# A change to a kernel

A Trainium2 kernel in Tile. Each change is traced through the code before it is run; then its result is given, and at the end why.

## The inputs

From the reference program:

~~~python
D_MODEL = 1024
BATCH = 1
SEQ = 128
DEPTH = 2
DEC_BATCH = 1
DEC_SEQ = 1024
PAST_LEN = 256
GRID_W = 64
N_EVEN = (DEPTH + 1) // 2
N_ODD = DEPTH // 2
HALF = D_MODEL // 2
S5_P = 16
S5_G = HALF // S5_P
S5_N = 64
S5_DT_MIN = 0.001
S5_DT_MAX = 0.1
DA_DK = 64
DA_DV = 2 * DA_DK
DA_HEADS = HALF // DA_DV
ROPE_THETA = 10000.0
ROPE_F = DA_DK // 4
Q_BLOCK = 128
SC_WIDTH = 3
LRU_WIDTH = HALF
LRU_BLOCKS = 8
LRU_BS = LRU_WIDTH // LRU_BLOCKS
LRU_CONV = 4
LRU_C = 8.0
D_FF = 2816
FFN_CONV = 3
AB_IN = 4 * HALF
CD_IN = 3 * HALF + 2 * LRU_WIDTH
EPS = 1e-6
kernel_name = "hybrid_s5_diffattn_shortconv_rglru_dit_step"
~~~

The reference program's inputs, by name, type and shape:

~~~text
x_prompt: float32 [1, 128, 1024]
x_sample: float32 [1, 1024, 1024]
cache_attn_k: float32 [1, 1, 256, 4, 2, 64]
cache_attn_v: float32 [1, 1, 256, 4, 128]
state_s5: float32 [1, 1, 2, 2, 32, 64]
state_rglru: float32 [1, 1, 2, 512]
c: float32 [1, 1024]
c_ctx: float32 [1024]
w_mod: float32 [2, 1024, 6144]
b_mod: float32 [2, 6144]
norm_g: float32 [2, 4, 1024]
w_in_ab: float32 [1, 1024, 2048]
w_out_ab: float32 [1, 1024, 1024]
s5_lam_re: float32 [1, 2, 32, 64]
s5_lam_im: float32 [1, 2, 32, 64]
s5_log_dt: float32 [1, 2, 32]
s5_b: float32 [1, 2, 2, 32, 64, 16]
s5_c: float32 [1, 2, 2, 32, 16, 64]
s5_d: float32 [1, 512]
s5_w_glu: float32 [1, 512, 512]
s5_b_glu: float32 [1, 512]
da_lam: float32 [1, 4, 64]
da_g: float32 [1, 128]
w_in_cd: float32 [1, 1024, 2560]
w_out_cd: float32 [1, 1024, 1024]
sc_conv_w: float32 [1, 3, 512]
lru_conv_w: float32 [1, 4, 512]
lru_conv_b: float32 [1, 512]
lru_w_a: float32 [1, 2, 8, 64, 64]
lru_b_a: float32 [1, 2, 512]
lru_w_x: float32 [1, 2, 8, 64, 64]
lru_b_x: float32 [1, 2, 512]
lru_lam: float32 [1, 2, 512]
ffn_w_up: float32 [2, 1024, 5632]
ffn_conv_w: float32 [2, 3, 5632]
ffn_conv_b: float32 [2, 5632]
ffn_w_down: float32 [2, 2816, 1024]
~~~

## The kernel

This version passes the check below. Parts that the changes do not touch are left out, as marked.

~~~python
import itertools
import math
from contextlib import ExitStack
import numpy as np
import concourse.bass as bass
import concourse.tile as tile
from concourse import mybir
F32 = mybir.dt.float32
F32R = mybir.dt.float32r
AF = mybir.ActivationFunctionType
OP = mybir.AluOpType
AX = mybir.AxisListType
PSUM = bass.MemoryType.PSUM
DRAM = bass.MemoryType.DRAM
T = 1152
TS = 1024
NT = 9
D = 1024
NFB = 22
# ... lines 20 to 27 stand in the diff
    pos = np.stack([(t // 64).astype(np.float32), (t % 64).astype(np.float32)])
    d = np.arange(128) % 64
    ang = pos[d // 32] * inv[d % 16][:, None]
    ang = ang.astype(np.float32)
    sign = np.where((d % 32) // 16 == 0, -1.0, 1.0).astype(np.float32)[:, None]
    rope = np.stack([np.cos(ang), np.sin(ang) * sign]).astype(np.float32)
# ... lines 34 to 44 left out
class K:
    def __init__(self, tc, a, o, ctx):
        self.tc, self.nc, self.a, self.o = tc, tc.nc, a, o
        self.P = lambda name, bufs, **kw: tc.tile_pool(name=name, bufs=bufs, **({} if kw.get("space") == DRAM else {"reuse_waits": "tile"}), **kw)
        self.dram = {}
        self.lastw, self.wdma = None, []
        P = lambda name, bufs, **kw: ctx.enter_context(self.P(name, bufs, **kw))
        self.dr = P("dr", 1, space=DRAM)
        self.cst = P("cst", 1)
        self._n = 0
    def nm(self, s="t"):
        self._n += 1
        return f"{s}_{self._n}"
    def scratch(self, name, shape):
        if name not in self.dram:
            self.dram[name] = self.dr.tile(list(shape), F32, name=name)
        return self.dram[name]
    def const(self, shape, name, dt=F32):
        return self.cst.tile(list(shape), dt, name=name)
    def sm(self, shape, name="sm"):
        n = int(np.prod(shape[1:]))
        return self.small.tile(list(shape), F32, tag=f"{name}{n}", name=name)
    def mm3(self, ps, xs, ys, first=True, last=True):
# ... lines 68 to 76 left out
    def split(self, raw, shape, eng=None):
        nc = self.nc
        hi = self.whi.tile(shape, F32R, tag="whi", name=self.nm("whi"))
        nc.scalar.activation(hi, raw, AF.Copy)
        lo = self.w.tile(shape, F32R, tag="w", name=self.nm("wlo"))
        (eng or nc.vector).tensor_tensor(lo, raw, f(hi), op=OP.subtract)
        return hi, lo
    def split_w(self, src, shape, eng=None):
        raw = self.wr.tile(shape, F32, tag="wr", name=self.nm("wr"))
# ... lines 86 to 90 left out
        return self.split(raw, shape, eng)
    def wcol(self, w, c0):
        return self.split_w(w[:, c0:c0 + 128].rearrange("(k p) c -> p k c", p=128), [128, 8, 128])
    def setup(self):
        nc, a = self.nc, self.a
        self.misc = self.const([128, 290], "misc")
        nc.sync.dma_start(self.misc, a["c_misc"])
        self.id = self.misc[:, 0:128]
        self.eye16 = self.misc[0:16, 128:144]
        self.sgn = self.misc[:, 144:145]
        self.rmask = self.misc[:, 146:290]
        self.mhalf = self.const([128, 1], "mhalf")
        nc.vector.memset(self.mhalf, -0.5)
        self.ones = self.const([128, 1], "ones")
# ... lines 105 to 116 stand in the diff
        v = self.sm([128, m], name + "v")
        nc.gpsimd.tensor_scalar(v[:p], ss, 1.0 / n, EPS, op0=OP.mult, op1=OP.add)
        r = self.sm([128, m], name)
        mh = self.mhalf[:p] if m == 1 else self.mhalf[:p].to_broadcast([p, m])
        nc.gpsimd.tensor_tensor(r[:p], v[:p], mh, op=OP.pow)
        return r[:p]
    def silu_cols(self, psp, tmp):
        nc, a = self.nc, self.a
        raw = tmp.tile([16, 128], F32, name="craw")
        nc.sync.dma_start(raw[0:8], a["c"].rearrange("o (k p) -> (o k) p", p=128))
        nc.sync.dma_start(raw[8:16], a["c_ctx"].rearrange("(k p) -> k p", p=128))
        act = tmp.tile([16, 128], F32, name="cact")
        nc.scalar.activation(act, raw, AF.Silu)
        ps = psp.tile([128, 16], F32, tag="pt", name="silps")
# ... lines 131 to 134 left out
    def finish_row(self, ps, l, j, h0, w, rowp, tag, col=None):
        nc, a = self.nc, self.a
        bufs = {"bufs": 2} if tag == "V" else {}
# ... lines 138 to 140 left out
        nc.vector.tensor_tensor(r, ps, bm, op=OP.add)
# ... lines 142 to 152 left out
            t = psp.tile([128, n, 2], F32, tag="ps", name=self.nm("mct"))
# ... lines 154 to 156 left out
    def rows(self, l, j):
        return self.scratch(f"rows{l}{j}", [2, D])
    def mod_pe(self, l, js, psp, rowp, tag, cols=None):
        nc, a = self.nc, self.a
        for j in js:
            for h in range(2):
                ps = psp.tile([2, 512], F32, tag="ps", name=self.nm("mps"))
                for q in range(4):
                    wt = self.wr.tile([128, 2, 512], F32, tag="wr", name=self.nm("wm"))
# ... lines 166 to 185 left out
    def mod_dve(self, l, j, h0, w, pool, psp, pstag, rowp, tag):
        nc, a = self.nc, self.a
        acc = [pool.tile([128, w], F32, tag="macc", bufs=2, name=self.nm("macc")) for _ in range(2)]
        for k in range(8):
            wt = pool.tile([128, w], F32, tag="mw", bufs=3, name=self.nm("mw"))
# ... lines 191 to 197 left out
        ps = psp.tile([128, w], F32, tag=pstag, name=self.nm("mps"))
        for v in range(2):
            hi = pool.tile([128, w], F32R, tag="mw", bufs=3, name=self.nm("mhi"))
            nc.scalar.activation(hi, acc[v], AF.Copy)
            lo = pool.tile([128, w], F32R, tag="mw", bufs=3, name=self.nm("mlo"))
# ... lines 203 to 206 left out
    def table(self, pool, tag, l, j, v, c0=0, w=D):
        nc = self.nc
        t = pool.tile([128, w], F32, tag=tag, name=self.nm(f"tab{l}{j}{v}_"))
        nc.scalar.dma_start(t, self.rows(l, j)[v:v + 1, c0:c0 + w].to_broadcast([128, w]))
        return t
    def sumsq(self, y, junk, n=""):
        nc = self.nc
        w = D // len(y)
        ss = self.sm([128, len(y)], "ss" + n)
        for i, p in enumerate(y):
            nc.scalar.activation(junk[:, i * w:i * w + w], p, AF.Square, accum_out=ss[:, i:i + 1])
        if len(y) == 2:
            s1 = self.sm([128, 1], "s1" + n)
            nc.vector.tensor_tensor(s1, ss[:, 0:1], ss[:, 1:2], op=OP.add)
            return s1
        return ss
    def post(self, x, y, tmp, ga):
        nc = self.nc
        w = D // len(y)
        rs = self.rstd(self.sumsq(y, tmp if self.junk is None else self.junk), D)
        for i, p in enumerate(y):
# ... lines 228 to 251 stand in the diff
        wh, wl = W
        for i0, i1 in ch:
            ps = psp.tile([128, 512], F32, tag=tag, name=self.nm("pps"))
            o = ps[:, :i1 - i0]
            self.mm3(o, [(wh[:, k, :], wl[:, k, :]) for k in range(8)],
                     [(hh[:, k, i0:i1], hl[:, k, i0:i1]) for k in range(8)])
            use(o, i0, i1)
    def tp(self, shape):
        n = int(np.prod(shape[1:]))
        if self.tpt is None or self.tpo + n > self.STn:
            self.tpt = self.ST.tile([128, self.STn], F32, tag=self.STt, name=self.nm("tp"))
            self.tpo = 0
        v = self.tpt[:shape[0], self.tpo:self.tpo + n]
# ... lines 265 to 268 left out
    def tt(self, a, b, op, out=None, eng=None):
        if out is None:
            out = self.tp(a.shape)
        (eng or self.nc.vector).tensor_tensor(out, a, b, op=op)
        return out
    def mul(self, a, b, out=None):
        return self.tt(a, b, OP.mult, out)
    def add(self, a, b, out=None):
# ... lines 277 to 279 left out
    def ts(self, a, s0, s1=None, op0=OP.mult, op1=OP.add, out=None):
# ... lines 281 to 287 left out
    def expm1(self, x, one=0.0):
# ... lines 289 to 294 left out
        c1 = 0.693359375
# ... lines 296 to 314 left out
        t1 = self.mul(ai, bi)
        t2 = self.mul(ar, bi)
        t3 = self.mul(ai, br)
# ... lines 318 to 326 left out
        C = lambda shape, name: self.s5c.tile(list(shape), F32, name=name)
        def cols(dst, src, rows=32):
# ... lines 329 to 351 left out
        c1 = float(np.float32(6.28125))
# ... lines 353 to 359 left out
        sh = self.tp([128, 32])
        nc.scalar.activation(sh, ang, AF.Sin, scale=0.5)
        cm = self.ts(self.mul(sh, sh), -2.0)
        cs = self.ts(cm, 1.0, None, OP.add)
# ... lines 364 to 387 left out
        for _ in range(3):
# ... lines 389 to 402 left out
        self.ts(ui, self.sgn, None, out=self.Li[:, 0])
# ... lines 404 to 422 left out
        lo = slice(64, 128)
        self.ini, self.rin = C([128, 2, 32], "ini"), C([128, 2, 32], "rin")
        nc.vector.tensor_copy(self.ini, self.h0)
        t0, t1, t2, t3 = (self.tp([128, 32]) for _ in range(4))
# ... lines 427 to 434 left out
        ps = psp.tile([16, 32], F32, tag="p5", bufs=2, name="dps")
# ... lines 436 to 438 left out
    def s5_prep(self, b, psp):
        nc, a = self.nc, self.a
        G_ = 4
        g0 = G_ * b
        L = lambda shape, n: self.SL.tile(list(shape), F32, tag="L", name=self.nm(n))
        Q = lambda tag, shape: self.SP.tile(list(shape), F32, tag=tag, bufs={"et": 2, "b": 5, "d": 4}[tag], name=self.nm(tag))
        V, G = nc.vector, nc.gpsimd
        pb = lambda x, w: x[:, :, g0:g0 + G_].rearrange("q i g -> q g i")[:, :, :, None].to_broadcast([128, G_, w, 16])
        E = [L([128, G_, 144], "E") for _ in range(2)]
# ... lines 448 to 483 left out
        cc, bb = (x[:, :, g0 % 8:g0 % 8 + 4] for x in self.ccbb)
        ca = [self.SC.tile([128, G_, 10, 16], F32, tag=f"ca{r}", bufs=2, name=self.nm("ca")) for r in range(2)]
        bc = lambda x, n: x[:, :, None, :].to_broadcast([128, G_, n, 16])
        for r, x0, x1, op in ((0, 0, 1, OP.add), (1, 1, 0, OP.subtract)):
# ... lines 488 to 512 left out
        M = L([128, G_, 128], "M")
        for j in range(8):
            nc.scalar.dma_start(M[j * 16:j * 16 + 16], kt[:, :, (7 - j) * 16:(7 - j) * 16 + 128])
        W = self.SC.tile([128, G_, 2, 128], F32, tag="W", bufs=2, name=self.nm("W"))
        for r, x1, op in ((0, 1, OP.subtract), (1, 0, OP.add)):
# ... lines 518 to 526 left out
    def s5_main(self, b, tabs, psp):
        nc = self.nc
        ca, M, W, E = tabs
        G_ = 4
        g0 = G_ * b
        fb, f0 = divmod(g0, 8)
        S = lambda shape, n: self.ST.tile(list(shape), F32, tag="S", name=self.nm(n))
        V, G = nc.vector, nc.gpsimd
        lo, up = slice(64, 128), slice(0, 64)
        u = self.U[fb][:, f0:f0 + G_]
        R = S([128, G_, 144], "R")
# ... lines 538 to 551 left out
        G.tensor_tensor(x[0], x[0], x[1], op=OP.add)
        V.tensor_tensor(x[2], x[2], x[3], op=OP.subtract)
# ... lines 554 to 594 left out
        V = nc.vector
        fin = self.ST.tile([128, 2, 32], F32, tag="S", name="fin")
        t = self.ST.tile([128, 4, 32], F32, tag="S", name="fint4")
        for sl, m, add0, add1 in ((slice(0, 64), 4, OP.subtract, OP.add), (slice(64, 128), 0, OP.add, OP.subtract)):
# ... lines 599 to 603 left out
        ps = psp.tile([64, 128], F32, tag="p5", bufs=2, name="finps")
# ... lines 605 to 617 left out
        Y, G = {}, {}
        blocks = [(q, k) for q in range(4) for k in range(4)]
        def load(i):
            if i < 16:
                q, k = blocks[i]
                y = tile("y", NY)
                nc.sync.dma_start(y.rearrange("p (j c) -> p j c", j=8), ys[k, :, :, q * 36:q * 36 + 36])
                Y[i] = y.rearrange("p (j c) -> p c j", j=8)
        def split(i):
            if i < 16:
                h, l = G[i] = tile("g", NG, F32R), tile("g", NG, F32R)
                pin(nc.scalar.activation(v(h), Y[i], AF.Copy))
                pin((nc.vector if i >= NG // 2 else nc.gpsimd).tensor_tensor(v(l), Y[i], f(v(h)), op=OP.subtract))
# ... lines 631 to 640 left out
        raws, W = [], []
# ... lines 642 to 699 left out
        sh, sc = cols
# ... lines 701 to 719 left out
            hh = big.tile([128, 8, T], F32R, tag="big", name="hh")
            hl = big.tile([128, 8, T], F32R, tag="big", name="hl")
# ... lines 722 to 744 left out
                u = QT.tile([128, 8, 144], F32, tag="U", bufs=2, name=self.nm("u"))
# ... lines 746 to 776 left out
    def ctx_kv(self, psp):
        nc, a = self.nc, self.a
        QT = self.QT
# ... lines 780 to 783 left out
            ps = psp.tile([128, 2, 128], F32, tag="ps", name=self.nm("ckps"))
            for b in range(2):
                nc.tensor.transpose(ps[:, b], ck[:, b, h * 128:h * 128 + 128], self.id)
            o = QT.tile([128, 2, 256], F32, tag="V", bufs=2, name=self.nm("cko"))
# ... lines 788 to 791 left out
        cv = QT.tile([128, 2, 512], F32, tag="Q", name="cv")
# ... lines 793 to 795 left out
        nc.vector.tensor_tensor(cv, cv, ch, op=OP.subtract)
        for x, y in ((0, ch), (1, cv)):
            nc.sync.dma_start(vh[x, 0:256].rearrange("(b t) e -> t b e", t=128), y)
    def qkv_v(self, hh, hl, psp):
        nc, a = self.nc, self.a
        QT = self.QT
# ... lines 802 to 809 left out
                ps = psp.tile([128, 512], F32, tag="ps", name=self.nm("vps"))
# ... lines 811 to 813 left out
                v = QT.tile([128, 2, 256], F32, tag="V", bufs=2, name=self.nm("v"))
# ... lines 815 to 819 left out
                    v = QT.tile([128, 2, 256], F32, tag="V", bufs=2, name=self.nm("v"))
                    nc.scalar.activation(v[:, 0], ps[:, :256], AF.Copy)
                    nc.sync.dma_start(self.o["o_v"][0, 0].rearrange("t h e -> t (h e)")[:, cs], v[:, 0])
    def qkv_qk(self, hh, hl, psp, fill):
        nc, a = self.nc, self.a
        QT = self.QT
# ... lines 826 to 840 left out
                    tp = psp.tile([128, 128], F32, tag="ps", name=self.nm("nkps"))
                    nc.tensor.transpose(tp, r[:, TS:T], self.id)
                    nk = QT.tile([128, 2, 256], F32, tag="V", bufs=2, name=self.nm("nk"))
# ... lines 844 to 876 left out
    def attn(self):
# ... lines 878 to 880 left out
        with ExitStack() as ctx:
            P = lambda name, bufs, **kw: ctx.enter_context(self.P(name, bufs, **kw))
# ... lines 883 to 934 left out
                A = u.A[m] = psA.tile([128, 1536], F32, tag="A", name=self.nm("sA"))
# ... lines 936 to 970 left out
            def H(u, b, act):
                if b in groups(u):
                    k = min(4, u.n // 128 - b)
                    vh, vl = (x[:, b:b + k, u.i * 128:u.i * 128 + 128] for x in u.w)
                    if act:
                        pin(nc.scalar.activation(vh, u.wf[b][:, :k], AF.Copy))
                    else:
                        pin(nc.vector.tensor_copy(vh, u.wf[b][:, :k]))
                    late = u in us[-2:]
                    pin((nc.vector if late else nc.gpsimd).tensor_tensor(vl, u.wf[b][:, :k], f(vh), op=OP.subtract))
            def sums(u, sp):
                for j, b in enumerate(u.qb):
                    pin(nc.tensor.matmul(sp[:, j:j + 1], o2[u.h][:, b * 128:b * 128 + 128], self.ones, start=True, stop=True))
# ... lines 984 to 1015 left out
                of = osb.tile([128, 258], F32, tag="of", name=self.nm("of"))
# ... lines 1017 to 1064 left out
            S(us[0], 1)
            S(us[1], 0)
            for k in range(N + 3):
                do(M, k, 1)
                do(M, k + 1, 0)
                do(E, k, 1)
# ... lines 1071 to 1077 stand in the diff
                if k == N - 1:
                    hctx[2].close()
                    hctx[0].close()
                    wo = self.mctx.enter_context(self.P("wo", 7, side="right"))
                    raws = self.out_raw(a["w_out_ab"][0], (4, 5, 6, 7, 0, 1, 2, 3), [(wo, "wo", D)])
                    raws = itertools.chain([next(raws) for _ in range(7)], raws)
                    g = lambda n=1: [next(glu, None) for _ in range(n)]
                    self.psG = self.mctx.enter_context(self.P("psG", 4, space=PSUM, side="right"))
                do(W_, k - 1, 0)
                do(T_, k - 1, 4)
                do(C, k, 0)
                do(H, k - 2, 8, False)
                do(C, k, 1)
                do(H, k - 2, 0, False)
# ... lines 1092 to 1118 left out
    def rows_cols(self, srcs, psp, tag, out):
        nc = self.nc
        done = 0
        rows = []
# ... lines 1123 to 1126 left out
            r = self.mid.tile([128, 128], F32, tag="mid", name=self.nm("rows"))
# ... lines 1128 to 1138 left out
    def out_raw(self, w_out, ks, places, prev=None):
        for n, k in enumerate(ks):
            p, t, w = places[n % len(places)]
            raw = [p.tile([128, w], F32, tag=t, name=self.nm("wo")) for _ in range(D // w)]
# ... lines 1143 to 1146 left out
            yield k, raw, w
    def out_split(self, raws, W, sigs=None):
        nc = self.nc
        C = self.C1.tile([128, 8, D], F32R, tag="C1", name=self.nm("Wo"))
        for n, (k, raw, w) in enumerate(raws):
            if k < 4:
                hi, lo = (p.tile([128, D], F32R, tag=t, name=self.nm("wo")) for p, t in ((self.whi, "whi"), (self.w, "w")))
            else:
                hi, lo = C[:, k * 2 - 8], C[:, k * 2 - 7]
            for i, r in enumerate(raw):
                h, l = (x[:, i * w:i * w + w] for x in (hi, lo))
                ins = nc.scalar.activation(h, r, AF.Copy)
                if sigs:
                    self.behind(ins, sigs(n))
# ... lines 1161 to 1167 stand in the diff
        ysc = self.scratch(f"y{l}", [8, 128, T])
        for t in range(NT):
            ts = slice(t * 128, t * 128 + 128)
            if l == 0:
                rb = self.rsb.tile([128, 4, 128], F32, tag="rb", name=self.nm("rb"))
                nc.sync.dma_start(rb, self.scratch("rs", [4, NT, 128])[None, :, t].to_broadcast([128, 4, 128]))
            yr = self.mid.tile([128, 8, 128], F32, tag="mid", name=self.nm("yr"))
            kept = keep if t == 0 else {}
            runs = [slice(s, min([k for k in kept if k > s] + [8])) for s in range(8) if s not in kept and (s == 0 or s - 1 in kept)]
            for s in runs:
                nc.sync.dma_start(yr[:, s], ysc[s, :, ts].rearrange("k p t -> p k t"))
            x = self.mid.tile([128, D], F32, tag="mid", name=self.nm("x"))
            i = nc.sync.dma_start(x, xin(t))
            if t == 0:
                self.behind(i, self.lastw)
            yh, yl = (self.mid.tile([128, 8, 128], F32R, tag="mid", name=self.nm(n)) for n in ("yh", "yl"))
            if l == 0:
                nc.vector.scalar_tensor_tensor(yr[:, 4:8], yr[:, 4:8], self.dag, rb, op0=OP.mult, op1=OP.mult)
            for s, y in [(s, yr[:, s]) for s in runs] + [(k, y[:, ts]) for k, y in kept.items()]:
                nc.scalar.activation(yh[:, s], y, AF.Copy)
                nc.vector.tensor_tensor(yl[:, s], y, f(yh[:, s]), op=OP.subtract)
            ps = [self.ps.tile([128, 512], F32, tag="ps", name=self.nm("ops")) for _ in range(2)]
            groups = [[0, 1, 2], [4, 5, 6], [3, 7]] if l and t < 2 else [range(8)]
            for ks in groups:
                for h in range(2):
                    sl = slice(h * 512, h * 512 + 512)
                    self.mm3(ps[h], [(yh[:, k], yl[:, k]) for k in ks], [[x[:, sl] for x in W[k]] for k in ks],
                             first=ks[0] == 0, last=ks[-1] == 7)
# ... lines 1196 to 1202 stand in the diff
        nc = self.nc
        w_up, w_down = self.a["ffn_w_up"][l], self.a["ffn_w_down"][l]
        cst = self.cvc[l]
        pend = []
        for fb in range(NFB):
            mh = self.mid.tile([128, T], F32R, tag="mid", name=self.nm("mh"))
            ml = self.mid.tile([128, T], F32R, tag="mid", name=self.nm("ml"))
            W = [self.wcol(w_up, b * 128) for b in (fb, NFB + fb)]
            for c, (i0, i1, o0, o1) in enumerate(CHF):
                no = o1 - o0
                g = []
                for s in range(2):
                    b = fb + s * NFB
                    cw = [cst[:, j * 44 + b:j * 44 + b + 1] for j in range(4)]
                    cc = self.cv.tile([128, 386], F32, tag="cv", name=self.nm("cc"))
# ... lines 1218 to 1251 left out
            if back:
                self.mod_piece(*back.pop(0))
        self.down(pend, acc, w_down)
    def down(self, grp, acc, w_down):
        nc = self.nc
        W = [self.split_w(w_down[fb * 128:(fb + 1) * 128, :], [128, D], nc.gpsimd) for _, _, fb in grp]
        for t in range(NT):
            ts = slice(t * 128, t * 128 + 128)
            for h in range(2):
                ps = self.pd.tile([128, 512], F32, tag="pd", name=self.nm("dps"))
                sl = slice(h * 512, h * 512 + 512)
                self.mm3(ps, [(mh[:, ts], ml[:, ts]) for mh, ml, _ in grp], [(wh[:, sl], wl[:, sl]) for wh, wl in W])
                if grp[0][2] == 0:
# ... lines 1265 to 1271 stand in the diff
            x = p.tile([128, D], F32, tag=g, name=self.nm("x"))
            nc.sync.dma_start(x, xin[t * 128:t * 128 + 128])
# ... lines 1274 to 1299 stand in the diff
        z = self.exp(self.ts(ay, -1.0))
        d = self.ts(z, 2.0, None, OP.add)
        self.nc.vector.reciprocal(d, d)
        w = self.mul(z, d)
        w2 = self.mul(w, w)
        p = self.ts(w2, 1.0 / 17, 1.0 / 15)
        for n in range(13, 0, -2):
            p = self.mul(p, w2, p)
            p = self.ts(p, 1.0 / n, None, OP.add, out=p)
        p = self.mul(p, w, p)
        y = self.ts(y, 0.0, 8.0, OP.max, OP.mult)
        p = self.ts(p, 16.0, out=p)
        return self.add(p, y)
    def mixer1(self, hh, hl):
        nc, a = self.nc, self.a
        V, A = nc.vector, nc.scalar
        w = a["w_in_cd"][0]
        cc = self.lruc
# ... lines 1318 to 1320 left out
        M = lambda dt=F32, n="t": self.mid.tile([128, T], dt, tag="mid", name=self.nm(n))
        def tap(out, src, wc, d):
            for s, e in SEG:
                o0, o1 = s + max(0, -d), e - max(0, d)
                V.scalar_tensor_tensor(out[:, o0:o1], src[:, o0 + d:o1 + d], wc, out[:, o0:o1], op0=OP.mult, op1=OP.add)
        keep = {}
# ... lines 1327 to 1329 left out
        def P(c0, use):
            self.proj(self.wcol(w, c0), hh, hl, self.ps, "ps", CH, use)
# ... lines 1332 to 1342 left out
            L = self.C1.tile([128, 6, T], F32, tag="C1", name=self.nm("L"))
# ... lines 1344 to 1395 left out
        ps = self.pt.tile([128, 512], F32, tag="pt", name="lfps")
# ... lines 1397 to 1401 left out
    def lru_consts(self):
# ... lines 1403 to 1411 left out
        self.ts(c8, 0.5, out=self.hc)
        self.ts(c8, -1.0, out=self.nc8)
        self.lfin = self.const([128, 8], "lfin")
    def gate_w(self, j):
        nc, a = self.nc, self.a
        raw = self.wr.tile([128, 4, 128], F32, tag="wr", name=self.nm("lwr"))
        nc.gpsimd.memset(raw, 0.0)
        for d in range(2):
            for s, nme in enumerate(("lru_w_a", "lru_w_x")):
                for q in range(2):
                    nc.scalar.dma_start(raw[q * 64:q * 64 + 64, d * 2 + s, q * 64:q * 64 + 64], a[nme][0, d, j * 2 + q])
        return self.split(raw, [128, 4, 128])
    def phase_c(self, late):
        nc, a = self.nc, self.a
        with ExitStack() as ctx:
# ... lines 1427 to 1435 stand in the diff
                next(glu, None)
# ... lines 1437 to 1463 stand in the diff
                self.ffn(0, hh, hl, acc, back)
            assert not back
            self.junk = P("junk", 1).tile([128, D], F32, name="junk")
            GA = lambda l: [[self.table(self.whi, "whi", l, 5, 0)], [self.table(self.cv, "cv", l, 5, 1, h, 512) for h in (0, 512)]]
# ... lines 1468 to 1484 stand in the diff
            self.silu_cols(p, tmp)
        self.phase_a()
        self.late = ExitStack()
        self.phase_c(self.attn())
_INS = ["x_prompt", "x_sample", "cache_attn_k", "cache_attn_v", "state_s5", "state_rglru", "c", "c_ctx", "w_mod", "b_mod",
        "norm_g", "w_in_ab", "w_out_ab", "s5_lam_re", "s5_lam_im", "s5_log_dt", "s5_b", "s5_c", "s5_d", "s5_w_glu",
        "s5_b_glu", "da_lam", "da_g", "w_in_cd", "w_out_cd", "sc_conv_w", "lru_conv_w", "lru_conv_b", "lru_w_a", "lru_b_a",
        "lru_w_x", "lru_b_x", "lru_lam", "ffn_w_up", "ffn_conv_w", "ffn_conv_b", "ffn_w_down"]
_OUTS = {"o_yp": (1, 128, 1024), "o_ys": (1, 1024, 1024), "o_k": (1, 1, 128, 4, 2, 64), "o_v": (1, 1, 128, 4, 128),
         "o_s5": (1, 1, 2, 2, 32, 64), "o_lru": (1, 1, 2, 512)}
def kernel(**inputs):
    import concourse.bacc as _bacc
    from concourse.bass_utils import run_bass_kernel_spmd as _run
# ... lines 1498 to 1506 left out
    return tuple(r.results[0][n] for n in _OUTS)
~~~

## The check

Each version is built for the chip and then run in the instruction-level simulator with its race detector on. The run must end, and the outputs must be finite and agree with the reference within bounds. A version can fail by a data race, a semaphore race, a deadlock, NaN or inf, wrong values, a read of memory that it has not written, or a refusal by the build. The simulator fills memory that was never written with NaN and refuses most reads of bytes that still belong to an earlier tile. Tile gives a tile its slot at its first write; tiles of one tag take their slots in the order in which the code first writes them, while other ready work may be reordered; a deadlock over slots is found when the kernel is built.

## Change 1, to the kernel above

~~~diff
--- before.py
+++ after.py
@@ -20,8 +20,82 @@
 EPS = 1e-6
 CH = ((0, 384), (384, 768), (768, 1152))
 CHF = ((0, 386, 0, 385), (384, 770, 385, 769), (768, 1152, 769, 1152))
+HT = T // 2
 def f(ap):
     return ap.bitcast(F32)
+def two(ap):
+    return ap.rearrange("p (c j) -> p c j", j=HT // 2)
+class Whole:
+    def __init__(self, hh, hl):
+        self.h = hh, hl
+    def put(self, k, t, q, ps, sc, sh):
+        nc = k.nc
+        h = k.cv.tile([128, 4, 128], F32, tag="cv", name=k.nm("h"))
+        for i in range(4):
+            b = q * 4 + i
+            nc.scalar.activation(h[:, i], ps[:, i], AF.Identity, scale=sc[:, b:b + 1], bias=sh[:, b:b + 1])
+        hv, lv = (x[:, q * 4:q * 4 + 4, t * 128:t * 128 + 128] for x in self.h)
+        nc.vector.tensor_copy(hv, h)
+        nc.gpsimd.tensor_tensor(lv, h, f(hv), op=OP.subtract)
+class Blocks:
+    def __init__(self, k):
+        new = lambda tag, n, dt=F32R: k.big.tile([128, 4, HT], dt, tag=tag, name=k.nm(n))
+        self.raw, self.lo, self.hi = {}, {}, {}
+        self.raw["11"] = new("r11", "b11", F32)
+        for x in ("T1", "T2"):
+            self.lo[x], self.hi[x] = new(x + "l", x + "l"), new(x + "h", x + "h")
+        for x in ("12", "22", "21"):
+            self.raw[x] = new("r" + x, "b" + x, F32)
+    def put(self, k, t, q, ps, sc, sh):
+        nc = k.nc
+        V, G, A = nc.vector, nc.gpsimd, nc.scalar
+        for n in range(2):
+            c0, c1 = max(t * 128, n * HT), min(t * 128 + 128, n * HT + HT)
+            if c0 < c1:
+                for i in range(4):
+                    b = q * 4 + i
+                    A.activation(self.raw["12"[q] + "12"[n]][:, i, c0 - n * HT:c1 - n * HT], ps[:, i, c0 - t * 128:c1 - t * 128],
+                                 AF.Identity, scale=sc[:, b:b + 1], bias=sh[:, b:b + 1])
+        if t * 128 + 128 > HT and q:
+            cs = slice(max(t * 128 - HT, 0), t * 128 + 128 - HT)
+            R = lambda x: self.raw[x][:, :, cs]
+            t1, t2 = (k.cv.tile([128, 4, 128], F32, tag="cv", name=k.nm("t"))[:, :, :cs.stop - cs.start] for _ in range(2))
+            V.tensor_tensor(t1, R("12"), R("11"), op=OP.subtract)
+            V.tensor_tensor(t2, R("22"), t1, op=OP.subtract)
+            for x, s, e in (("T2", t2, V), ("T1", t1, G)):
+                h, l = self.hi[x][:, :, cs], self.lo[x][:, :, cs]
+                A.activation(h, s, AF.Copy)
+                e.tensor_tensor(l, s, f(h), op=OP.subtract)
+    def rest(self, k):
+        nc = k.nc
+        V, G, A = nc.vector, nc.gpsimd, nc.scalar
+        new = lambda n, tag=None: (k.big if tag else k.big2).tile([128, 4, HT], F32R, tag=tag or "big2", name=k.nm(n))
+        def split(x, src, e):
+            for i in range(4):
+                A.activation(self.hi[x][:, i], src[i], AF.Copy)
+                e.tensor_tensor(self.lo[x][:, i], src[i], f(self.hi[x][:, i]), op=OP.subtract)
+        raw = {x: [r[:, i] for i in range(4)] for x, r in self.raw.items()}
+        temp = lambda: [t[:, i] for t in [k.mid.tile([128, 2, HT], F32, tag="cc", bufs=4, name=k.nm("tf")) for _ in range(2)] for i in range(2)]
+        self.hi["11"], self.lo["11"] = new("h11"), new("l11")
+        split("11", raw["11"], V)
+        t3 = temp()
+        for i in range(4):
+            G.tensor_tensor(t3[i], raw["22"][i], raw["12"][i], op=OP.subtract)
+        self.hi["22"], self.lo["22"] = new("h22"), new("l22", "r12")
+        split("22", raw["22"], V)
+        t4 = temp()
+        for i in range(4):
+            V.tensor_tensor(t4[i], raw["21"][i], f(self.hi["T2"][:, i]), op=OP.subtract)
+        self.hi["21"], self.lo["21"] = new("h21", "r22"), new("l21", "r11")
+        split("21", raw["21"], G)
+        self.hi["T3"], self.lo["T3"] = new("T3h"), new("T3l")
+        split("T3", t3, V)
+        for i in range(4):
+            V.tensor_tensor(t4[i], t4[i], f(self.lo["T2"][:, i]), op=OP.subtract)
+        self.hi["T4"], self.lo["T4"] = new("T4h"), new("T4l")
+        split("T4", t4, V)
+    def __getitem__(self, x):
+        return self.hi[x], self.lo[x]
 def host_constants():
     inv = np.float32(10000.0) ** (-np.arange(16, dtype=np.float32) / np.float32(16))
     t = np.arange(TS)
@@ -105,12 +179,6 @@
         nc.vector.memset(self.ones, 1.0)
         self.epsc = self.const([128, 1], "epsc")
         nc.vector.memset(self.epsc, EPS)
-        self.sel = []
-        for v in range(2):
-            s = self.const([128, 128], f"sel{v}", F32R)
-            nc.vector.memset(f(s), 0.0)
-            nc.vector.memset(f(s[:, v:v + 1]), 1.0)
-            self.sel.append(s)
     def rstd(self, ss, n, name="rs"):
         nc = self.nc
         p, m = ss.shape
@@ -228,24 +296,17 @@
             sl = slice(i * w, i * w + w)
             nc.vector.tensor_tensor(tmp[:, sl], p, ga[:, sl], op=OP.mult)
         nc.vector.scalar_tensor_tensor(x, tmp, rs, x, op0=OP.mult, op1=OP.add)
-    def pre(self, t, x, tmp, cols, hh, hl):
+    def pre(self, t, x, tmp, cols, H):
         nc = self.nc
         sc, sh = (c[:, int(t == 8)] for c in cols)
         rs = self.rstd(self.sumsq([x], tmp, "q"), D, "q")
         nc.vector.tensor_scalar(tmp, x, rs, None, op0=OP.mult)
-        ts = slice(t * 128, t * 128 + 128)
         for q in range(2):
             ps = self.pt.tile([128, 4, 128], F32, tag="pt", name=self.nm("tps"))
-            h = self.cv.tile([128, 4, 128], F32, tag="cv", name=self.nm("h"))
             for i in range(4):
                 b = q * 4 + i
                 nc.tensor.transpose(ps[:, i], tmp[:, b * 128:(b + 1) * 128], self.id)
-            for i in range(4):
-                b = q * 4 + i
-                nc.scalar.activation(h[:, i], ps[:, i], AF.Identity, scale=sc[:, b:b + 1], bias=sh[:, b:b + 1])
-            hv = hh[:, q * 4:q * 4 + 4, ts]
-            nc.vector.tensor_copy(hv, h)
-            nc.gpsimd.tensor_tensor(hl[:, q * 4:q * 4 + 4, ts], h, f(hv), op=OP.subtract)
+            H.put(self, t, q, ps, sc, sh)
     def xsrc(self, t):
         return self.a["x_sample"][0, t * 128:(t + 1) * 128, :] if t < 8 else self.a["x_prompt"][0]
     def proj(self, W, hh, hl, psp, tag, ch, use):
@@ -1071,7 +1132,6 @@
                 do(S, k + 1, 1)
                 if us[k + 1:] and us[k + 1].h == 2 and us[k + 1].c == 4:
                     hctx[1].close()
-                    self.rsb = self.late.enter_context(self.P("rsb", 1, side="right"))
                     self.mctx = self.late.enter_context(ExitStack())
                     glu = self.glu(self.mctx.enter_context(self.P("gp", 1, side="right")), pin)
                     next(glu)
@@ -1161,7 +1221,7 @@
                 nc.vector.tensor_tensor(l, r, f(h), op=OP.subtract)
             W[k] = hi, lo
             yield
-    def mixer_out(self, l, W, xin, xout, hh, hl, keep={}):
+    def mixer_out(self, l, W, xin, xout, H, keep={}):
         nc = self.nc
         ga = [self.table(self.C2, "C2", l, 2, 0), self.table(self.whi, "whi", l, 2, 1)]
         cols = self.mod_cols(l, (4, 3), self.nrm, "n", self.pt, "pt", 2)
@@ -1196,7 +1256,7 @@
             tmp = self.nrm.tile([128, D], F32, tag="n", name=self.nm("tmp"))
             self.post(x, ps, tmp, ga[t == 8])
             nc.sync.dma_start(xout[ts], x)
-            self.pre(t, x, tmp, cols, hh, hl)
+            self.pre(t, x, tmp, cols, H)
     def mod_piece(self, l, j, h0, w=256):
         self.mod_dve(l, j, h0, w, self.mp, self.pt, "pt", self.rp, "r")
     def ffn(self, l, hh, hl, acc, back):
@@ -1265,7 +1325,7 @@
                     nc.vector.tensor_copy(acc[t][:, sl], ps)
                 else:
                     nc.vector.tensor_tensor(acc[t][:, sl], acc[t][:, sl], ps, op=OP.add)
-    def ffn_end(self, acc, xin, ga, out=None, xout=None, cols=None, hh=None, hl=None):
+    def ffn_end(self, acc, xin, ga, xout, cols, H):
         nc = self.nc
         for t in range(NT):
             p, g = (self.wr, "wr") if t % 2 else (self.nrm, "n")
@@ -1274,26 +1334,203 @@
             y = acc[t]
             rs = self.rstd(self.sumsq([y], self.junk), D)
             g = ga[t == 8]
-            if out and t == 8:
-                zs = []
-                for i in range(2):
-                    z = self.cv.tile([128, 512], F32, tag="cv", name=self.nm("z"))
-                    nc.vector.tensor_tensor(z, y[:, i * 512:i * 512 + 512], g[0][:, i * 512:i * 512 + 512] if len(g) == 1 else g[i], op=OP.mult)
-                    zs.append(z)
-                for i in range(2):
-                    sl = slice(i * 512, i * 512 + 512)
-                    nc.vector.scalar_tensor_tensor(x[:, sl], zs[i], rs, x[:, sl], op0=OP.mult, op1=OP.add)
-                    nc.sync.dma_start(out(t)[:, i * 512:i * 512 + 512], x[:, i * 512:i * 512 + 512])
-                if out is None:
-                    self.pre(t, x, y, cols, hh, hl)
-                continue
             for i, p in enumerate(g):
                 sl = slice(i * D // len(g), (i + 1) * D // len(g))
                 nc.vector.scalar_tensor_tensor(y[:, sl], y[:, sl], rs, p, op0=OP.mult, op1=OP.mult)
             nc.vector.tensor_tensor(y, y, x, op=OP.add)
-            nc.sync.dma_start(out(t) if out else xout[t * 128:t * 128 + 128], y)
-            if out is None:
-                self.pre(t, y, x, cols, hh, hl)
+            nc.sync.dma_start(xout[t * 128:t * 128 + 128], y)
+            self.pre(t, y, x, cols, H)
+    def pair(self, raw, eng, pool, tag, bufs=None):
+        p = pool.tile([128, 2] + list(raw.shape)[1:], F32R, tag=tag, name=self.nm("wp"), **({"bufs": bufs} if bufs else {}))
+        self.nc.scalar.activation(p[:, 0], raw, AF.Copy)
+        eng.tensor_tensor(p[:, 1], raw, f(p[:, 0]), op=OP.subtract)
+        return p
+    def up(self, l, H, early):
+        nc = self.nc
+        V, G, A = nc.vector, nc.gpsimd, nc.scalar
+        w_up = self.a["ffn_w_up"][l]
+        tt = lambda e, o, x, y, op: e.tensor_tensor(o, x, y, op=op)
+        wt = lambda tag, bufs: self.wr.tile([128, 8, 128], F32, tag=tag, bufs=bufs, name=self.nm("w" + tag))
+        W2 = HT // 2
+        class Fb:
+            pass
+        fbs = [Fb() for _ in range(NFB)]
+        def load(n):
+            u = fbs[n]
+            u.g, u.v = wt("g", 2), wt("v", 2)
+            for r, b in ((u.v, NFB + n), (u.g, n)):
+                nc.sync.dma_start(r, w_up[:, b * 128:b * 128 + 128].rearrange("(k p) c -> p k c", p=128))
+        def sums(n, part):
+            u = fbs[n]
+            if part == 0:
+                u.s = wt("s", 1)
+                u.w = {"11": u.g[:, 0:4], "12": u.g[:, 4:8], "21": u.v[:, 0:4], "22": u.v[:, 4:8], "S1": u.s[:, 0:4], "S2": u.s[:, 4:8]}
+                w = u.w
+                tt(G, w["S1"], w["21"], w["22"], OP.add)
+                tt(G, w["S2"], w["S1"], w["11"], OP.subtract)
+            else:
+                w = u.w
+                tt(G, w["12"], w["12"], w["S2"], OP.subtract)
+                tt(G, w["21"], w["11"], w["21"], OP.subtract)
+        PRODS = (("S2", "T2", "b", G), ("S1", "T1", "e", V), ("11", "11", "a", V), ("S4", "22", "e", G), ("12", "21", "a", V),
+                 ("S3", "T3", "b", V), ("22", "T4", "b", V))
+        def split(n, i):
+            u = fbs[n]
+            if i == 0:
+                u.s = wt("s", 1)
+                w = u.w = {"11": u.g[:, 0:4], "12": u.g[:, 4:8], "21": u.v[:, 0:4], "22": u.v[:, 4:8], "S1": u.s[:, 0:4], "S2": u.s[:, 4:8]}
+                tt(G, w["S1"], w["21"], w["22"], OP.add)
+                tt(G, w["S2"], w["S1"], w["11"], OP.subtract)
+            u.p[i] = self.pair(u.w[PRODS[i][0]], PRODS[i][3], self.wr, "p", 3)
+            if i == 1:
+                w = u.w
+                w["S4"], w["S3"] = w["S2"], w["21"]
+                tt(G, w["S4"], w["12"], w["S2"], OP.subtract)
+                tt(G, w["S3"], w["11"], w["21"], OP.subtract)
+        def prod(n, i):
+            u = fbs[n]
+            _, x, bank, _ = PRODS[i]
+            first = i < 3
+            if first:
+                u.bank[bank] = self.ps.tile([128, 2, 512], F32, tag=bank, bufs=2 if bank == "b" else 1, name=self.nm("s" + bank))
+            ps = u.bank[bank]
+            y = H[x]
+            steps = [(u.p[i][:, w, k], y[j][:, k]) for k in range(4) for w, j in ((0, 0), (0, 1), (1, 0))]
+            for m, (w, z) in enumerate(steps):
+                for c in range(2):
+                    nc.tensor.matmul(ps[:, c, :W2], w, z[:, c * W2:c * W2 + W2], start=first and m == 0, stop=m == len(steps) - 1)
+        def evict(n, i):
+            u = fbs[n]
+            B = lambda x: u.bank[x][:, :, :W2]
+            new = lambda tag, m: self.mid.tile([128, 2, HT], F32, tag=tag, bufs=2, name=self.nm(m))
+            if i == 1:
+                X, U = new("xu", "X"), new("xu", "U")
+                u.x, u.y, u.u2, u.u3 = two(X[:, 0]), two(X[:, 1]), two(U[:, 0]), two(U[:, 1])
+                A.activation(u.y, B("e"), AF.Copy)
+            elif i == 2:
+                A.activation(u.x, B("a"), AF.Copy)
+                tt(V, u.u2, u.x, B("b"), OP.add)
+            elif i == 3:
+                u.C = [new("C", "C")]
+                tt(V, two(u.C[0][:, 1]), u.u2, B("e"), OP.add)
+            elif i == 4:
+                A.activation(two(u.C[0][:, 0]), B("a"), AF.Copy)
+            elif i == 5:
+                tt(V, u.u3, u.x, B("b"), OP.add)
+                u.C.append(new("C", "C"))
+                tt(G, two(u.C[1][:, 1]), u.u3, u.y, OP.add)
+            elif i == 6:
+                tt(V, two(u.C[1][:, 0]), u.x, B("b"), OP.add)
+        order = [(0, i) for i in range(6)]
+        for n in range(1, NFB):
+            order += [(n, 0), (n - 1, 6)] + [(n, i) for i in range(1, 6)]
+        order.append((NFB - 1, 6))
+        for u in fbs:
+            u.p, u.bank = {}, {}
+        load(0)
+        load(1)
+        split(0, 0)
+        split(0, 1)
+        rests = []
+        for m, (n, i) in enumerate(order):
+            if m + 2 < len(order):
+                split(*order[m + 2])
+            prod(n, i)
+            if m == 0:
+                H.rest(self)
+            if i == 5:
+                rests.append(self.up_rest(l, n, fbs[n].C))
+            if rests and next(rests[0], 1):
+                rests.pop(0)
+            evict(n, i)
+            if i == 6 and n + 2 < NFB:
+                load(n + 2)
+            if m == len(order) - 2:
+                early()
+        for r in rests:
+            for _ in r:
+                pass
+    def up_rest(self, l, fb, C):
+        nc = self.nc
+        cst = self.cvc[l]
+        g = []
+        def row(s):
+            b = fb + s * NFB
+            cw = [cst[:, j * 44 + b:j * 44 + b + 1] for j in range(4)]
+            src = C[s].rearrange("p n c -> p (n c)")
+            cc = self.mid.tile([128, T], F32, tag="cc", bufs=4, name=self.nm("cc"))
+            g.append(cc)
+            nc.scalar.activation(cc, src, AF.Identity, bias=cw[3], scale=cw[1])
+            yield
+            for j, d in ((0, -1), (2, 1)):
+                for s0, s1 in ((0, TS), (TS, T)):
+                    o0, o1 = s0 + max(0, -d), s1 - max(0, d)
+                    nc.vector.scalar_tensor_tensor(cc[:, o0:o1], src[:, o0 + d:o1 + d], cw[j], cc[:, o0:o1], op0=OP.mult, op1=OP.add)
+                yield
+        yield from row(0)
+        nc.scalar.activation(g[0], g[0], AF.Gelu_apprx_tanh)
+        yield from row(1)
+        h, m = g
+        nc.vector.tensor_tensor(m, h, m, op=OP.mult)
+        nc.scalar.activation(h.bitcast(F32R), m, AF.Copy)
+        nc.gpsimd.tensor_tensor(m, m, h, op=OP.subtract)
+        for x, y in enumerate((h, m)):
+            nc.sync.dma_start(self.scratch(f"m{l}", [2, NFB, 128, T])[x, fb], y)
+        yield
+    GROUPS = (range(0, 8), range(8, 15), range(15, 22))
+    def down_w(self, l, fb):
+        nc = self.nc
+        raw = self.wrd.tile([128, D], F32, tag="wr", name=self.nm("wr"))
+        nc.sync.dma_start(raw, self.a["ffn_w_down"][l, fb * 128:fb * 128 + 128])
+        pool, tag = (self.wd0, "wd0") if fb < 4 or 15 <= fb < 19 else (self.wd1, "wd1")
+        self.Wd[fb] = self.pair(raw, nc.gpsimd if fb % 2 else nc.vector, pool, tag)
+    def down_rows(self, l, gi, t):
+        m = self.scratch(f"m{l}", [2, NFB, 128, T])
+        fbs = self.GROUPS[gi]
+        mt = self.dm.tile([128, 2, len(fbs), 128], F32R, tag="dm", name=self.nm("mt"))
+        for x in range(2):
+            self.nc.gpsimd.dma_start(mt[:, x], m[x, fbs[0]:fbs[-1] + 1, :, t * 128:t * 128 + 128].rearrange("f p t -> p f t"))
+        return mt
+    def down2(self, l, rows, finish):
+        nc = self.nc
+        W, acc = self.Wd, []
+        todo = list(range(8, NFB))
+        for fb in range(4, 8):
+            self.down_w(l, fb)
+        for gi, fbs in enumerate(self.GROUPS):
+            n = len(fbs)
+            for ts in ((0, 1),) + tuple((t,) for t in range(2, NT)) if gi == 0 else tuple((t,) for t in range(NT)):
+                mts = [rows.pop((gi, t)) if (gi, t) in rows else self.down_rows(l, gi, t) for t in ts]
+                pss = [self.bank2("dps") for _ in ts]
+                for i, fb in enumerate(fbs):
+                    for ps, mt in zip(pss, mts):
+                        for j, (x, y) in enumerate(((0, 0), (1, 0), (0, 1))):
+                            for h in range(2):
+                                nc.tensor.matmul(ps[:, h], mt[:, x, i], W[fb][:, y, h * 512:h * 512 + 512],
+                                                 start=i == 0 and j == 0, stop=i == n - 1 and j == 2)
+                for t, ps in zip(ts, pss):
+                    pv = ps.rearrange("p h c -> p (h c)")
+                    if gi == 0:
+                        acc.append(self.acc.tile([128, D], F32, tag="acc", name=self.nm("acc")))
+                        nc.scalar.activation(acc[t], pv, AF.Copy)
+                    else:
+                        nc.vector.tensor_tensor(acc[t], acc[t], pv, op=OP.add)
+                    if todo and todo[0] < self.GROUPS[min(gi + 1, 2)][-1] + 1:
+                        self.down_w(l, todo.pop(0))
+                    if gi == 2:
+                        finish(t, acc[t], pv)
+    def bank2(self, name):
+        return self.ps.tile([128, 2, 512], F32, tag="ps", name=self.nm(name))
+    def ffn_fin(self, t, y, junk, xin, ga, out):
+        nc = self.nc
+        x = self.wrd.tile([128, D], F32, tag="wr", name=self.nm("x"))
+        nc.sync.dma_start(x, xin)
+        rs = self.rstd(self.sumsq([y], junk), D)
+        for i in range(2):
+            sl = slice(i * 512, i * 512 + 512)
+            nc.vector.scalar_tensor_tensor(y[:, sl], y[:, sl], rs, ga[:, sl], op0=OP.mult, op1=OP.mult)
+            nc.vector.tensor_tensor(y[:, sl], y[:, sl], x[:, sl], op=OP.add)
+            nc.sync.dma_start(out[:, sl], y[:, sl])
     def softplus_c(self, lamc):
         y = self.ts(lamc, -1.0)
         ay = self.tt(y, lamc, OP.max)
@@ -1427,9 +1664,25 @@
             P = lambda name, bufs, **kw: ctx.enter_context(self.P(name, bufs, **kw))
             self.cst = P("cst2", 1)
             self.small = P("smallc", 4)
-            self.A = P("A", 1)
-            self.C1, self.wr, self.w, self.whi, self.C2 = P("C1", 1), P("wr", 2), P("w", 4), P("whi", 5), P("C2", 1)
-            self.cv, self.nrm = P("cv", 4), P("nrm", 2)
+            with ExitStack() as rctx:
+                with ExitStack() as lctx:
+                    rows = self.layers(late, lctx, rctx)
+                P = lambda name, bufs, **kw: rctx.enter_context(self.P(name, bufs, **kw))
+                self.wd1, self.acc = P("wd1", 11), P("acc", 9)
+                self.ps = P("psd", 4, space=PSUM)
+                ga = []
+                def finish(t, y, junk):
+                    if t == 0:
+                        ga.extend(self.table(self.wrd, "wr", 1, 5, v) for v in range(2))
+                    self.ffn_fin(t, y, junk, self.x3[t * 128:t * 128 + 128], ga[t == 8],
+                                 self.o["o_ys"][0, t * 128:t * 128 + 128] if t < 8 else self.o["o_yp"][0])
+                self.down2(1, rows, finish)
+    def layers(self, late, fctx, rctx):
+        nc, a = self.nc, self.a
+        with ExitStack() as ctx:
+            P = lambda name, bufs, **kw: ctx.enter_context(self.P(name, bufs, **kw))
+            self.wr, self.cv, self.w, self.C1 = P("wr", 2), P("cv", 4), P("w", 4), P("C1", 1)
+            self.mid, self.nrm, self.whi, self.C2 = P("mid", 6), P("nrm", 2), P("whi", 5), P("C2", 1)
             glu, raws = late
             W = {}
             for _ in self.out_split(raws, W, lambda n: self.sigs[n]):
@@ -1437,27 +1690,37 @@
             for _ in glu:
                 pass
             self.mctx.close()
-            self.mid = P("mid", 6)
-            self.B = P("B", 1)
+            self.late.close()
+            hctx = ctx.enter_context(ExitStack())
+            PR = lambda name, bufs: hctx.enter_context(self.P(name, bufs, side="right"))
+            self.A, self.B = PR("A", 1), PR("B", 1)
             self.ps = P("ps", 4, space=PSUM)
             self.pd = P("pd", 2, space=PSUM)
             self.pt = P("pt", 2, space=PSUM)
             self.ST, self.STt, self.STn = self.mid, "mid", T
             x1, x2, x3 = (self.scratch(n, [T, D]) for n in ("x1", "x2", "x3"))
+            self.x3 = x3
             H = lambda: (self.A.tile([128, 8, T], F32R, tag="A", name=self.nm("hh")),
                          self.B.tile([128, 8, T], F32R, tag="B", name=self.nm("hl")))
             def ACC():
                 a8 = self.C1.tile([128, 8, D], F32, tag="C1", name=self.nm("acc"))
                 a1 = self.C2.tile([128, D], F32, tag="C2", name=self.nm("acc"))
                 return [a8[:, t] for t in range(8)] + [a1]
-            self.cvc = [self.const([128, 176], f"cvc{l}") for l in range(2)]
+            c0 = P("c0", 1)
+            self.sel = []
+            for v in range(2):
+                s = c0.tile([128, 128], F32R, name=f"sel{v}")
+                nc.vector.memset(f(s), 0.0)
+                nc.vector.memset(f(s[:, v:v + 1]), 1.0)
+                self.sel.append(s)
+            self.cvc = [p.tile([128, 176], F32, name=f"cvc{l}") for l, p in enumerate((c0, self.cst))]
             for l in range(2):
                 cw = a["ffn_conv_w"][l].rearrange("j c -> (j c)")
                 self.rows_cols([(cw, 132), (a["ffn_conv_b"][l], 44)], self.pt, "pt", self.cvc[l])
             self.junk = None
             hh, hl = H()
-            self.mixer_out(0, W, self.xsrc, x1, hh, hl)
-            self.late.close()
+            with self.P("rsb", 1) as self.rsb:
+                self.mixer_out(0, W, self.xsrc, x1, Whole(hh, hl))
             acc = ACC()
             back = [(0, 5, h) for h in range(0, D, 256)] + [(1, j, h) for j in (1, 0, 2, 4, 3, 5) for h in range(0, D, 256)]
             with self.P("mp", 1) as self.mp, self.P("rp", 2) as self.rp:
@@ -1468,17 +1731,32 @@
             hh, hl = H()
             ga = GA(0)
             cols = self.mod_cols(1, (1, 0), self.nrm, "n", self.pt, "pt", 2)
-            self.ffn_end(acc, x1, ga, None, x2, cols, hh, hl)
+            self.ffn_end(acc, x1, ga, x2, cols, Whole(hh, hl))
             self.tpt = None
             self.lru_consts()
             keep = self.mixer1(hh, hl)
-            hh, hl = H()
+            hctx.close()
+            bctx = rctx.enter_context(ExitStack())
+            self.big = bctx.enter_context(self.P("big", 1, side="right"))
             for _ in self.out_split(self.out_raw(a["w_out_cd"][0], range(8), [(self.nrm, "n", D)] * 2 + [(self.cv, "cv", 512)] * 2 + [(self.C2, "C2", D), (self.wr, "wr", D)] + [(self.nrm, "n", D)] * 2, self.wdma[-3]), W):
                 pass
-            self.mixer_out(1, W, lambda t: x2[t * 128:t * 128 + 128], x3, hh, hl, keep)
-            acc = ACC()
-            self.ffn(1, hh, hl, acc, [])
-            self.ffn_end(acc, x3, GA(1), lambda t: self.o["o_ys"][0, t * 128:t * 128 + 128] if t < 8 else self.o["o_yp"][0])
+            H = Blocks(self)
+            self.mixer_out(1, W, lambda t: x2[t * 128:t * 128 + 128], x3, H, keep)
+        P = lambda name, bufs, **kw: fctx.enter_context(self.P(name, bufs, **kw))
+        self.wr, self.mid, self.big2 = P("wru", 1), P("midu", 1), P("big2", 7)
+        self.ps = P("psu", 1, space=PSUM)
+        rows = {}
+        def early():
+            bctx.close()
+            R = lambda name, bufs: rctx.enter_context(self.P(name, bufs, side="right"))
+            self.wrd, self.dm, self.wd0 = R("wrd", 4), R("wd0", 4), R("dm", 3)
+            self.Wd = {}
+            for i in range(4):
+                self.down_w(1, i)
+                if i < 2:
+                    rows[0, i] = self.down_rows(1, 0, i)
+        self.up(1, H, early)
+        return rows
     def program(self):
         self.setup()
         with self.P("pts", 1, space=PSUM) as p, self.P("tmp", 1) as tmp:
~~~

### Trace

1. Hunks in order.
- Top: `HT`, `two`, `Whole`, `Blocks`. `Blocks` makes eight one-slot `big` tags of [128, 4, 576] and, in `rest`, tiles of `big2`.
- `setup`: `self.sel` moves out; it is rebuilt later in pool `c0`.
- `pre`, `mixer_out`, `ffn_end`: take `H` and call `H.put`.
- `attn`: the `rsb` pool moves to `layers`.
- New: `pair`, `up`, `up_rest`, `down_w`, `down_rows`, `down2`, `ffn_fin`, with pools `wru`, `midu`, `big2`, `psu`, `wrd`, `dm`, `wd0`, `wd1`, `acc`, `psd`.
- `phase_c` is split into `phase_c` and `layers`; the pools move sides.

2. Moved names. `self.sel` is written by two memsets per tile before `rows_cols`, `mod_cols` and `ffn` in `layers`. Users of `sel` in the earlier phases could only be in lines left out; none is printed. `rsb` is entered around the only printed reader, `mixer_out(0, ...)`. `self.late.close()` now comes right after `self.mctx.close()`, when only that context is left in it as printed.

3. `Blocks.put`: is each byte written before it is read? Tile t=4 covers columns 512 to 640. For n=0, c0..c1 = 512..576; for n=1, 576..640. At q=1, cs = `slice(0, 64)`. Raw "11" and "21" come from q=0, "12" and "22" from q=1 (`"12"[q] + "12"[n]`), so at q=1 all four pieces exist, "11" columns 0..64 from t=0. At t=8, cs = 448..576, complete. Nothing is read early.

4. `rest`: slot reuse. `big2` has 7 slots and receives h11, l11, h22, T3h, T3l, T4h, T4l: exactly 7. l22 takes tag "r12", whose last reader is t3, written before it; h21 takes "r22", read last by `split("22", ...)`; l21 takes "r11", read last by `split("11", ...)`. The `cc` tag has 4 slots: t3 uses two, t4 two. Each reuse follows its readers in code order, so these waits can be met.

5. `up`: PSUM. Tags a and e have one slot of two banks and b has two: 2+2+4 = 8 banks. Each half writes 288 fp32 columns into its own bank. For n=0, i=0 starts b, i=1 starts e, i=2 starts a; i=3 adds to e, i=4 to a, i=5 and 6 to b. The Trainium skill's PSUM page says a matmul without `first_mm` adds where the bit is set, which the starting product has done for the same columns. At (1,0) the second b slot is taken while (0,6) still adds to the first. No second start clears a bank still in use.

6. `up`: does `up_rest` read C before it is written? At (n,5) its first step reads C[0], filled at i=3 and i=4. Steps two and three fall at (n+1,0) and (n,6). Step four reads C[1], at (n+1,1), after `evict(n, 6)` has written C[1][:, 0] and `evict(n, 5)` its other half. There are seven steps per n and seven entries of `order` per n, so the list does not grow. For n=21 the tail loop drains the rest.

7. `early()` at m = len(order)-2, that is after `prod(21, 5)`. It closes `big`. The only product left, (21,6), reads H["T4"], which is in `big2`. Closed in time.

8. The pools that `early` opens: `self.wrd, self.dm, self.wd0 = R("wrd", 4), R("wd0", 4), R("dm", 3)`. By position, `self.dm` is the pool called "wd0" with 4 slots and `self.wd0` is the pool called "dm" with 3. Pool names do not steer allocation; the attribute does.
Space: wrd 4×4096 = 16384, self.dm 4×8192 = 32768, self.wd0 3×8192 = 24576, in all 73728. That equals the closed `big`, 8×9216 = 73728. With `wru` 32768, `midu` 36864 and `big2` 64512 the sum is 207872, against about 208 KiB usable; about 5,000 bytes remain for the constant pools, whose whole size is not printed. The swap itself alters no total, since both tiles are 8192 bytes.

9. Do three slots suffice for `self.wd0`? `down_w` picks it for `fb < 4 or 15 <= fb < 19`, with tag "wd0" and `pair` called without `bufs`, so the pool's 3 holds. `early` runs `for i in range(4): self.down_w(1, i)`: fb 0, 1 and 2 take slots 0, 1 and 2 at their first write, `self.nc.scalar.activation(p[:, 0], raw, AF.Copy)`. The fb 3 tile needs a fourth, so its first write must wait until one of W[0..2] is released.

10. When is W[0] released? Its readers are in `down2`, gi=0: `for i, fb in enumerate(fbs)` over 0..7, for ts (0,1), then t = 2..8. The last read of W[0] belongs to t=8. The first pass, ts=(0,1), runs fb 0, 1, 2 and then fb 3, whose matmul reads `W[fb][:, y, ...]` = Wd[3]. So W[3] waits for the t=8 matmuls of W[0], W[1] or W[2]; these come after the t=0 matmul that reads W[3], on the same engine. The same page has matmuls start and complete in program order. Moreover the t=2 and later matmuls need PSUM from `psd`, 4 tiles, which run out by t=4 unless the t=0 group, needing W[3], finishes.

11. Could reordering break the cycle? The t=8 matmuls of W[0] might be scheduled ahead only if their PSUM tiles were free. Tags take slots in code order: pss for t=0..3 hold the four slots, none evicted before its own fb 3 product. The t=4 tile cannot get a slot, so t=8 cannot run. The cycle stands on every order.

12. Remaining places. `wd1` with 11 slots: fb 4..7 and 8..14 make 11, and 19..21 come during gi=1, after gi=0 has released 4..6. `self.dm` with 4 slots: two rows at once at most, plus look-ahead. `psd` 4×2 = 8 banks. In `ffn_fin`, junk is `pv` in PSUM, written by ScalarE as fp32, legal. `wrd`: two tables and two x rotate over 4 slots, and `todo` is empty by gi=2, since 15..21 are loaded over nine t of gi=1.

13. Weighing: the data paths of the block product and the new down pass trace clean. The attribute swap leaves four simultaneously live weight tiles on three slots, a wait that nothing can meet on any schedule. The build's slot allocation should meet it before any simulated value is compared. The space sum, close as it is, is only a lesser risk. Forecast: a deadlock over the `wd0` slots.

Verdict before the run: it deadlocks (chance of passing: 4 in 100).

### Result

The version deadlocked.

~~~text
DeadlockException: Deadlock detected!
Tile wp_3535_25464 (needed by I-25465, InstActivation from kernel.py::1345) is waiting for a slot of tag 'wd0' of pool 'dm' (bufs=3); all of that tag's slots are held by wp_3527_25443, wp_3530_25451, wp_3533_25459.
Tile mt_3568_25818 (needed by I-25819, InstDMACopy from kernel.py::1492) is waiting for a slot of tag 'dm' of pool 'wd0' (bufs=4); all of that tag's slots are held by mt_3528_25446, mt_3531_25454, mt_3558_25700, mt_3563_25759.
Tile wr_3603_26306 (needed by I-26307, InstDMACopy from kernel.py::1484) is waiting for a slot of tag 'wr' of pool 'wrd' (bufs=4); all of that tag's slots are held by wr_3534_25462, wr_3591_26150, wr_3595_26202, wr_3599_26254.
If the tiles on a line above must be live at the same time, raise bufs= for their tag or give some of them another tag.
  line 1781, in kernel: with tile.TileContext(nc, schedule_with_timeline_sim=True) as tc:
~~~

## Trying a fix

Steps 8 to 10 found it: `wp_3535` is fb 3's pair, and `wp_3527`, `wp_3530`, `wp_3533` are fb 0 to 2 on the three slots of pool 'dm', bound to `self.wd0`. The 'dm' and 'wr' waits follow. Four slots must go to `self.wd0`, three to `self.dm`.

~~~diff
--- before.py
+++ after.py
@@ -1750,5 +1750,5 @@
             bctx.close()
             R = lambda name, bufs: rctx.enter_context(self.P(name, bufs, side="right"))
-            self.wrd, self.dm, self.wd0 = R("wrd", 4), R("wd0", 4), R("dm", 3)
+            self.wrd, self.wd0, self.dm = R("wrd", 4), R("wd0", 4), R("dm", 3)
             self.Wd = {}
             for i in range(4):
~~~

fb 0 to 3 then fit four slots, and fb 15 to 18 reuse them in the second group. `self.dm` drops to three: rows 0 and 1 are live together, the third slot serves look-ahead, and each row is released by its own products. Both tiles take 8192 bytes, so 73728 stays. A fault in the simulated values or a race behind the deadlock is the remaining risk; the block product's signs and the other slot counts recount correctly. Chance of passing: 88 in 100.

The patched version stopped with an error in the simulator.

~~~text
RuntimeError: I-20547: start=False matmul into se_3124_20486 outside an open accumulation group in that PSUM bank (none started, already stopped, or the data belongs to another group): missing start=True?
~~~

### A second try, on top of the first

The slot deadlock of the first try is gone; a second fault that it hid now shows, so the earlier cause was right and incomplete. `se_3124` is a tile of tag "e", by its number likely of fb 0. Product 1 starts that bank and closes it, because `stop=m == len(steps) - 1` ends every product. `evict` reads it, and product 3, the first later product in any bank, comes with `start=first and m == 0` false: a matmul outside any open group. Banks "a" (product 4) and "b" (products 5, 6) repeat the slip, which step 5 passed by the written-bits alone. Holding groups open would leave `evict` reading partial sums inside them, which this check may refuse. So each product starts its own group, and `evict` adds the partial sums already saved in `u.x`, `u.y`, `u.u2`, `u.u3`.

~~~diff
--- before.py
+++ after.py
@@ -1399,5 +1399,5 @@
             for m, (w, z) in enumerate(steps):
                 for c in range(2):
-                    nc.tensor.matmul(ps[:, c, :W2], w, z[:, c * W2:c * W2 + W2], start=first and m == 0, stop=m == len(steps) - 1)
+                    nc.tensor.matmul(ps[:, c, :W2], w, z[:, c * W2:c * W2 + W2], start=m == 0, stop=m == len(steps) - 1)
         def evict(n, i):
             u = fbs[n]
@@ -1414,12 +1414,13 @@
                 u.C = [new("C", "C")]
                 tt(V, two(u.C[0][:, 1]), u.u2, B("e"), OP.add)
+                tt(G, two(u.C[0][:, 1]), two(u.C[0][:, 1]), u.y, OP.add)
             elif i == 4:
-                A.activation(two(u.C[0][:, 0]), B("a"), AF.Copy)
+                tt(V, two(u.C[0][:, 0]), u.x, B("a"), OP.add)
             elif i == 5:
-                tt(V, u.u3, u.x, B("b"), OP.add)
+                tt(V, u.u3, u.u2, B("b"), OP.add)
                 u.C.append(new("C", "C"))
                 tt(G, two(u.C[1][:, 1]), u.u3, u.y, OP.add)
             elif i == 6:
-                tt(V, two(u.C[1][:, 0]), u.x, B("b"), OP.add)
+                tt(V, two(u.C[1][:, 0]), u.u3, B("b"), OP.add)
         order = [(0, i) for i in range(6)]
         for n in range(1, NFB):
~~~

Every group now opens and closes within one product, and in code order each bank is read before the next product overwrites it. The sums recount: product 3 adds to `u.u2` and `u.y`, 4 to `u.x`, 5 to `u.u2`, 6 to `u.u3`. `X` and `U` are last read at (n, 6), before (n+1, 1) makes new ones, so two slots of "xu" suffice. No tile is added. What remains is a fault later in the simulated run, in `down2` or `up_rest`. Chance of passing: 82 in 100.

The patched version passed the check.

The run confirms both repairs together: the slots suffice and each product's own group gives right values; the patched version was not run on a chip. One detail of the second try is off: in the patched code `X` is last read at (n, 5), and only `U` at (n, 6); the two slots of "xu" still suffice. The patch cures the fault for the check. It gives up accumulating two or three products in one PSUM bank, for one more engine add and a copy turned into an add. Ending a group only at its bank's last product would leave `evict` reading partial sums inside it; that is untested here, as is each hunk of the second try alone.

## Why change 1 failed

Two rules decide the case. From the code, and named by the first message: tiles of one tag that are live together need as many slots, and a tuple binds by position. Group 0 reads fb 0 to 7 for every t, so four "wd0" pairs are live at once; the old `down` had no such pool.

From the second message: a matmul with `start=False`, as this kernel issues it, needs an accumulation group still open in its bank. In `mixer_out`, `last=ks[-1] == 7` leaves the group open until its last part; in `up`, every product closed its own. The Trainium skill's PSUM page has `last_mm` without effect on hardware, so this second rule is the check's: there the written-bits would still make the later product add. From one product to the next the patch relies on neither, since no product adds to an earlier one in PSUM.

On a chip. The build stops while the instructions are being ordered, so no program exists and nothing reaches a chip.

The trace in hindsight. The forecast was right, by the real cause: steps 8 to 11 decided it. Step 5 holds for the written-bits but did not look at `stop`, so step 13's clean data path hid a second fault.

Step 3 is wrong about two pieces. The key is `"12"[q] + "12"[n]`, so raw "11" and "12" come from q=0, and "21" and "22" from q=1. Its conclusion stands, since by q=1 the loop over n has written the pieces before `put` reads them.

Step 6 is false: "seven steps per n and seven entries of `order` per n, so the list does not grow". A bare `yield` returns None, so a generator is popped only by an eighth call. From m=5 to 153 there are 149 calls, hence 18 pops of 22, and four generators (n=18 to 21) reach the tail, not n=21 alone. The places that step 6 gives to the steps therefore hold for n=0 only; for a greater n they come later, so C is still written before it is read.

No step counted fb 15 to 18, which also need four "wd0" slots, in the third group. Step 8's doubt about space rested on constants not fully printed; the patched version keeps the same 73728-byte sum and builds.

To carry over. When several pools are bound in one tuple assignment, match each attribute to its bufs by position, then count the tiles of each tag that must be live together. When several products share a PSUM bank, follow `stop` as well as `start`. When a generator is stepped by `next(g, 1)`, count the exhausting call too.
